# A change to a kernel

A Trainium2 kernel in raw Bass for eight cores. Each change is traced through the code before it is run; then its result is given, and at the end why.

## The reference

~~~python
import jax, jax.numpy as jnp
from jax import lax
import numpy as np
D_MODEL = 1024
BATCH = 16
SEQ = 2048
DEPTH = 2
N_MIXERS = 2
N_HGRN_LAYERS = (DEPTH + N_MIXERS - 1) // N_MIXERS
N_CONV_LAYERS = DEPTH // N_MIXERS
MEM_LEN = 256
HGRN_HEADS = 8
HGRN_DIM = D_MODEL // HGRN_HEADS
HGRN_CHUNK = 64
CONV_WIDTH = 31
XATTN_HEADS = 4
XATTN_DIM = D_MODEL // XATTN_HEADS
D_FF = 2816
RMS_EPS = 1e-6
LN_EPS = 1e-5
kernel_name = "hgrn2_conformer_conv_interleaved_macaron_memxattn"
def rms_norm(x, g):
    xf = x.astype(jnp.float32)
    y = xf * lax.rsqrt(jnp.mean(xf * xf, axis=-1, keepdims=True) + RMS_EPS)
    return (y * g.astype(jnp.float32)).astype(x.dtype)
def layer_norm(x, g, b):
    xf = x.astype(jnp.float32)
    mu = jnp.mean(xf, axis=-1, keepdims=True)
    var = jnp.mean(jnp.square(xf - mu), axis=-1, keepdims=True)
    y = (xf - mu) * lax.rsqrt(var + LN_EPS)
    return (y * g.astype(jnp.float32) + b.astype(jnp.float32)).astype(x.dtype)
def swiglu_ffn(h, w_in, w_out):
    gate, up = jnp.split(h @ w_in, 2, axis=-1)
    return (jax.nn.silu(gate) * up) @ w_out
def hgrn2_mixer(h, w_in, head_norm, w_out, lb):
    B, S, D = h.shape
    n_chunks = S // HGRN_CHUNK
    f32 = jnp.float32
    q, f, i, g = jnp.split(h @ w_in, 4, axis=-1)
    q = jax.nn.silu(q.astype(f32))
    ff = f.astype(f32)
    lbf = lb.astype(f32)
    log_forget = jnp.log(lbf + (1.0 - lbf) * jax.nn.sigmoid(ff))
    k = (1.0 - lbf) * jax.nn.sigmoid(-ff)
    v = i.astype(f32)
    def to_chunks(t):
        return t.reshape(B, n_chunks, HGRN_CHUNK, HGRN_HEADS, HGRN_DIM).transpose(1, 0, 3, 2, 4)
    causal = jnp.tril(jnp.ones((HGRN_CHUNK, HGRN_CHUNK), dtype=bool))
    def chunk_step(state, inp):
        qb, kb, vb, gb = inp
        G = jnp.cumsum(gb, axis=2)
        o_inter = jnp.einsum('bhtk,bhkv->bhtv', qb * jnp.exp(G), state)
        diff = G[:, :, :, None, :] - G[:, :, None, :, :]
        decay = jnp.exp(jnp.where(causal[None, None, :, :, None], diff, -jnp.inf))
        scores = jnp.einsum('bhtk,bhsk,bhtsk->bhts', qb, kb, decay)
        o_intra = jnp.einsum('bhts,bhsv->bhtv', scores, vb)
        G_last = G[:, :, -1:, :]
        k_dec = kb * jnp.exp(G_last - G)
        new_state = state * jnp.exp(G_last[:, :, 0, :, None]) + jnp.einsum('bhsk,bhsv->bhkv', k_dec, vb)
        return new_state, o_inter + o_intra
    state0 = jnp.zeros((B, HGRN_HEADS, HGRN_DIM, HGRN_DIM), f32)
    _, o = lax.scan(chunk_step, state0, (to_chunks(q), to_chunks(k), to_chunks(v), to_chunks(log_forget)))
    o = o.transpose(1, 0, 3, 2, 4).reshape(B, S, HGRN_HEADS, HGRN_DIM).astype(h.dtype)
    o = rms_norm(o, head_norm.reshape(HGRN_HEADS, HGRN_DIM)).reshape(B, S, D)
    o = o * jax.nn.silu(g)
    return o @ w_out
def conformer_conv_mixer(h, w_in, b_in, dw, dw_b, ln_g, ln_b, w_out, b_out):
    D = h.shape[-1]
    a, gate = jnp.split(h @ w_in + b_in, 2, axis=-1)
    u = a * jax.nn.sigmoid(gate)
    u = lax.conv_general_dilated(
        u, dw.astype(u.dtype)[:, None, :], window_strides=(1,),
        padding=[(CONV_WIDTH - 1, 0)],
        dimension_numbers=('NWC', 'WIO', 'NWC'), feature_group_count=D) + dw_b
    u = jax.nn.silu(layer_norm(u, ln_g, ln_b))
    return u @ w_out + b_out
def memory_cross_attention(h, mem_n, wq, wkv, wo):
    B, S, D = h.shape
    q = (h @ wq).reshape(B, S, XATTN_HEADS, XATTN_DIM)
    k, v = jnp.split(mem_n @ wkv, 2, axis=-1)
    k = k.reshape(B, MEM_LEN, XATTN_HEADS, XATTN_DIM)
    v = v.reshape(B, MEM_LEN, XATTN_HEADS, XATTN_DIM)
    s = jnp.einsum('bshd,bmhd->bhsm', q, k).astype(jnp.float32) * (XATTN_DIM ** -0.5)
    p = jax.nn.softmax(s, axis=-1).astype(v.dtype)
    o = jnp.einsum('bhsm,bmhd->bshd', p, v).reshape(B, S, D)
    return o @ wo
def setup_inputs(seed: int = 0) -> dict:
    key = jax.random.key(seed)
    ks = iter(jax.random.split(key, 40))
    D, F, L = D_MODEL, D_FF, DEPTH
    nA, nB = N_HGRN_LAYERS, N_CONV_LAYERS
    def w(shape, fan_in):
        return jax.random.normal(next(ks), shape, jnp.float32) * (fan_in ** -0.5)
    def gain(shape):
        return 1.0 + 0.02 * jax.random.normal(next(ks), shape, jnp.float32)
    def bias(shape):
        return 0.02 * jax.random.normal(next(ks), shape, jnp.float32)
    return {
        "x": jax.random.normal(next(ks), (BATCH, SEQ, D), jnp.float32),
        "mem": jax.random.normal(next(ks), (BATCH, MEM_LEN, D), jnp.float32),
        "ffn1_norm": gain((L, D)),
        "ffn1_w_in": w((L, D, 2 * F), D),
        "ffn1_w_out": w((L, F, D), F),
        "mix_norm": gain((L, D)),
        "hgrn_w_in": w((nA, D, 4 * D), D),
        "hgrn_head_norm": gain((nA, D)),
        "hgrn_w_out": w((nA, D, D), D),
        "hgrn_lb_logits": 0.1 * jax.random.normal(next(ks), (nA + 1, D), jnp.float32),
        "conv_w_in": w((nB, D, 2 * D), D),
        "conv_b_in": bias((nB, 2 * D)),
        "conv_dw": w((nB, CONV_WIDTH, D), CONV_WIDTH),
        "conv_dw_b": bias((nB, D)),
        "conv_ln_g": gain((nB, D)),
        "conv_ln_b": bias((nB, D)),
        "conv_w_out": w((nB, D, D), D),
        "conv_b_out": bias((nB, D)),
        "xattn_norm": gain((L, D)),
        "xattn_wq": w((L, D, D), D),
        "xattn_wkv": w((L, D, 2 * D), D),
        "xattn_wo": w((L, D, D), D),
        "ffn2_norm": gain((L, D)),
        "ffn2_w_in": w((L, D, 2 * F), D),
        "ffn2_w_out": w((L, F, D), F),
        "mem_norm": gain((D,)),
        "final_norm": gain((D,)),
    }
def reference(x, mem, ffn1_norm, ffn1_w_in, ffn1_w_out, mix_norm,
              hgrn_w_in, hgrn_head_norm, hgrn_w_out, hgrn_lb_logits,
              conv_w_in, conv_b_in, conv_dw, conv_dw_b, conv_ln_g, conv_ln_b, conv_w_out, conv_b_out,
              xattn_norm, xattn_wq, xattn_wkv, xattn_wo,
              ffn2_norm, ffn2_w_in, ffn2_w_out, mem_norm, final_norm):
    mem_n = rms_norm(mem, mem_norm)
    lower_bounds = jnp.cumsum(jax.nn.softmax(hgrn_lb_logits.astype(jnp.float32), axis=0), axis=0)
    h = x
    for layer in range(DEPTH):
        h = h + 0.5 * swiglu_ffn(rms_norm(h, ffn1_norm[layer]), ffn1_w_in[layer], ffn1_w_out[layer])
        hn = rms_norm(h, mix_norm[layer])
        j = layer // N_MIXERS
        if layer % N_MIXERS == 0:
            mixed = hgrn2_mixer(hn, hgrn_w_in[j], hgrn_head_norm[j], hgrn_w_out[j], lower_bounds[j])
        else:
            mixed = conformer_conv_mixer(hn, conv_w_in[j], conv_b_in[j], conv_dw[j], conv_dw_b[j],
                                         conv_ln_g[j], conv_ln_b[j], conv_w_out[j], conv_b_out[j])
        h = h + mixed.astype(h.dtype)
        h = h + memory_cross_attention(rms_norm(h, xattn_norm[layer]), mem_n,
                                       xattn_wq[layer], xattn_wkv[layer], xattn_wo[layer])
        h = h + 0.5 * swiglu_ffn(rms_norm(h, ffn2_norm[layer]), ffn2_w_in[layer], ffn2_w_out[layer])
    return rms_norm(h, final_norm)
~~~

## The kernel

This version passes the check below. Parts that the changes do not touch are left out, as marked.

~~~python
import numpy as np
import concourse.bass as bass
import concourse.mybir as mybir
from concourse.bass_utils import run_bass_kernel_spmd
F32 = mybir.dt.float32
BF16 = mybir.dt.bfloat16
AF = mybir.ActivationFunctionType
ALU = mybir.AluOpType
D = 1024
KC = 8
FF = 2816
FC = 22
# ... lines 13 to 19 left out
SILU = "silu_and_others"
# ... lines 21 to 29 left out
        self.lo = lo
class Prog:
# ... lines 32 to 50 left out
    def op(self, eng, fn, reads=(), writes=(), dma=False, d=None, nbytes=0, tbl=None, part=False, after=(), brk=False):
        idx = len(self.ops)
        deps = set(after)
        bank = None
        for k in reads:
            w = self.last_w.get(k)
            if w is not None:
                deps.add(w)
            if k[0] == "ps":
                bank = k[1]
                self.bank_ops.setdefault(bank, []).append(idx)
        for k in writes:
            w = self.last_w.get(k)
            if w is not None:
                deps.add(w)
            deps.update(self.readers.get(k, ()))
            if k[0] == "ps":
                bank = k[1]
                self.bank_ops.setdefault(bank, []).append(idx)
        deps.discard(idx)
        if d is None:
            d = {"pe": 216.0, "act": 600.0, "dve": 710.0, "pool": 1270.0, "sp": 60.0}[eng]
            if dma and eng == "pool":
                d = 950.0
        self.ops.append(dict(eng=eng, fn=fn, deps=deps, dma=dma, signal=False, d=d, bank=bank, nbytes=nbytes, tbl=tbl, part=part, brk=brk))
        for k in reads:
            self.readers.setdefault(k, set()).add(idx)
        for k in writes:
            self.last_w[k] = idx
            self.readers[k] = set()
        return idx
# ... lines 82 to 260 left out
    def emit(self, sems, dma_sems):
# ... lines 262 to 297 left out
        half = len(dma_sems) // 2
# ... lines 299 to 318 left out
        def run(eng_name, eng):
            waited = {}
            for i in order[eng_name]:
# ... lines 322 to 339 left out
                ins = o["fn"](eng)
# ... lines 341 to 352 left out
class ABuf:
    def __init__(self, arena, off_bytes, n, dtype):
        esz = 4 if dtype == F32 else 2
        assert off_bytes % 4 == 0
        nb = n * esz
        assert nb % 4 == 0
# ... lines 359 to 362 left out
        self.ap = a if dtype == F32 else a.bitcast(BF16)
        assert tuple(self.ap.shape) == (128, n), (self.ap.shape, n)
    def keys(self, lo=0, hi=None):
        hi = self.n if hi is None else hi
        b0 = self.off + lo * self.esz
        b1 = self.off + hi * self.esz
        return [("pg", i) for i in range(b0 // PG, (b1 - 1) // PG + 1)]
class Carver:
# ... lines 371 to 377 left out
    def take(self, n, dtype):
        esz = 4 if dtype == F32 else 2
        nb = (n * esz + PG - 1) // PG * PG
        assert self.off + nb <= self.nbytes, ("arena overflow", self.off, nb, self.nbytes)
        b = ABuf(self.arena, self.off, n, dtype)
        self.off += nb
        return b
def build(T=2048, NSEQ=2, stages=None, dump=None):
    NT = T // 128
    NB = T // 512
    ALL = ["ffn1_0", "mix_0", "xattn_0", "ffn2_0", "ffn1_1", "mix_1", "xattn_1", "ffn2_1", "final"]
    stages = ALL if stages is None else stages
    nc = bass.Bass("TRN2", target_bir_lowering=False)
    def din(name, shape):
        return nc.dram_tensor(name, list(shape), F32, kind="ExternalInput").ap()
    x_d = din("x", [NSEQ, T, D])
    mem_d = din("mem", [NSEQ, MEM, D])
    ffn_norm_d = [din("ffn1_norm", [2, D]), din("ffn2_norm", [2, D])]
    ffn_win_d = [din("ffn1_w_in", [2, FC, 128, 2048]), din("ffn2_w_in", [2, FC, 128, 2048])]
    ffn_wout_d = [din("ffn1_w_out", [2, FC, 128, D]), din("ffn2_w_out", [2, FC, 128, D])]
    mix_norm_d = din("mix_norm", [2, D])
    hg_win_d = din("hgrn_w_in", [KC, 128, 4 * KC * 128])
# ... lines 400 to 406 stand in the diff
    xa_wq_d = din("xattn_wq", [2, 2, 128, KC * 512])
    xa_wkv_d = din("xattn_wkv", [2, 4, 128, KC * 512])
    xa_wo_d = din("xattn_wo", [2, 2, 128, KC * 512])
    mem_norm_d = din("mem_norm", [D])
    fin_norm_d = din("final_norm", [D])
    y_d = nc.dram_tensor("y", [NSEQ, T, D], F32, kind="ExternalOutput").ap()
    dbg_d = nc.dram_tensor("dbg", [128, 8, 512], F32, kind="ExternalOutput").ap() if dump is not None else None
    HNT_B = KC * T * 2
    ARENA_B = HNT_B + 92 * 1024
    from contextlib import ExitStack
    es = ExitStack()
    with es:
        def sb(name, shape, dt):
            return es.enter_context(nc.sbuf_tensor(name, list(shape), dt))
        h = sb("h", [128, NT, D], F32)
        arena = sb("arena", [128, ARENA_B // 4], F32)
# ... lines 423 to 426 left out
        ones = sb("ones", [128, 128], BF16)
        maskT = sb("maskT", [128, 128], BF16)
        stat = sb("stat", [128, 3, 32], F32)
        vecs = sb("vecs", [128, 16, 8], F32)
# ... lines 431 to 434 left out
        ps = es.enter_context(nc.psum_tensor("ps", [128, 8, 512], F32))
# ... lines 436 to 438 left out
        P = Prog()
        CV = Carver(arena, ARENA_B)
        CV.base = HNT_B
        hnT_buf = ABuf(arena, 0, KC * T, BF16)
        hnT = hnT_buf.ap.rearrange("p (c t) -> p c t", t=T)
        identf_b = ABuf(arena, ARENA_B - 16384, 128, F32)
        onesf_b = ABuf(arena, ARENA_B - 16384 + 512, 128, F32)
        identf, onesf = identf_b.ap, onesf_b.ap
        memt_buf = ABuf(arena, ARENA_B - 8192, 2 * D, F32)
        memt = memt_buf.ap.rearrange("p (t d) -> p t d", d=D)
        V_L0, V_L1, V_HN, V_BA, V_BG, V_DWB, V_LNG, V_LNB, V_LB, V_NHO, V_MID, V_LHO = range(12)
        def psk(b):
            return [("ps", b)]
        def psb(b):
            return ps[:, b.i, :]
        def psb16(b):
            return ps[:, b.i, :].bitcast(BF16)
        def load_x_tile(sq, tt, after=()):
            return P.op("sp", lambda e: e.dma_start(out=h[:, tt, :], in_=x_d[sq, tt * 128:(tt + 1) * 128, :]), writes=[("h", tt)], dma=True, nbytes=1 << 19, after=after)
# ... lines 458 to 461 left out
        P.op("pool", lambda e: e.tensor_copy(out=ones[:], in_=onesf[:]), reads=onesf_b.keys(), writes=["ones"], d=280)
# ... lines 463 to 466 left out
        def load_gain(slot, src, after=()):
# ... lines 468 to 476 left out
        def norm_stats(src_tile_ap, col, rkeys):
            P.op("act", lambda e: e.activation(out=junk[:], in_=src_tile_ap, func=AF.Square, accum_out=stat[:, 0, col:col + 1]), reads=rkeys, writes=[("ss", col), "junk"], d=1250)
        def rstd_of(c0, n, key):
            P.op("pool", lambda e: e.tensor_scalar(out=stat[:, 1, c0:c0 + n], in0=stat[:, 0, c0:c0 + n], scalar1=1.0 / D, scalar2=RMS_EPS, op0=ALU.mult, op1=ALU.add), reads=[("ss", c) for c in range(c0, c0 + n)], writes=[("sd", key)], d=200)
            P.op("pool", lambda e: e.tensor_tensor(out=stat[:, 2, c0:c0 + n], in0=stat[:, 1, c0:c0 + n], in1=mhalf[:, 0:n], op=ALU.pow), reads=[("sd", key), "mhalf"], writes=[("rstd", key)], d=800)
        def begin_norm(gain_src, after=()):
# ... lines 483 to 492 left out
        def norm_block(blk, g, skip_rstd=False):
            if not skip_rstd:
                block_rstd(blk)
            for tt in range(blk * 4, blk * 4 + 4):
# ... lines 497 to 504 left out
                if eng == "act":
                    fn = lambda e, tt=tt, b=b: e.activation(out=hnT[:, :, tt * 128:(tt + 1) * 128], in_=psb16(b).rearrange("p (c t) -> p c t", t=128), func=AF.Copy)
                else:
                    fn = lambda e, tt=tt, b=b: e.tensor_copy(out=hnT[:, :, tt * 128:(tt + 1) * 128], in_=psb16(b).rearrange("p (c t) -> p c t", t=128))
# ... lines 509 to 524 left out
        def wload(dst_ap, src_ap, wkeys, after=()):
            return P.op("pool", lambda e: e.dma_start(out=dst_ap, in_=src_ap), writes=wkeys, dma=True, nbytes=int(np.prod(dst_ap.shape)) * 4, after=after)
# ... lines 527 to 592 left out
        def emit_ffn(which, layer, hook, F=None):
# ... lines 594 to 605 left out
            def add(bank, s, o):
# ... lines 607 to 709 left out
        def emit_xattn(layer, hook):
# ... lines 711 to 722 left out
            rB = [CV.take(512, F32) for _ in range(2)]
# ... lines 724 to 735 left out
            for i in range(4):
                wv = wkv[i % 2].ap.rearrange("p (k n) -> p k n", n=512)
                if i < 2:
                    for c4 in range(4):
                        b = P.bank()
                        for k in range(KC):
                            P.op("pe", lambda e, b=b, k=k, c4=c4, wv=wv: e.matmul(ps[:, b.i, 0:MEM], lhsT=wv[:, k, c4 * 128:(c4 + 1) * 128], rhs=memnT[:, k, :], start=(k == 0), stop=(k == KC - 1)),
                                 reads=wkv[i % 2].keys() + ["memnT"], writes=psk(b), d=110)
                        P.op("act", lambda e, b=b, c=i * 4 + c4: e.activation(out=kTv[:, c, :], in_=ps[:, b.i, 0:MEM], func=AF.Copy, scale=float(256 ** -0.5)), reads=psk(b), writes=kT.keys())
                else:
                    for mt in range(2):
                        b = P.bank()
                        for k in range(KC):
                            P.op("pe", lambda e, b=b, k=k, mt=mt, wv=wv: e.matmul(psb(b), lhsT=memnT[:, k, mt * 128:(mt + 1) * 128], rhs=wv[:, k, :], start=(k == 0), stop=(k == KC - 1)),
                                 reads=wkv[i % 2].keys() + ["memnT"], writes=psk(b))
                        P.op("dve", lambda e, b=b, mt=mt, i=i: e.tensor_copy(out=vv[:, mt, (i - 2) * 512:(i - 1) * 512], in_=psb(b)), reads=psk(b), writes=vsb.keys())
                if i + 2 < 4:
                    load_kvblk(i + 2)
            for hf in range(2):
                wload(wov[:, hf], wo_d[hf].rearrange("p (k n) -> p k n", n=512), wo.keys(hf * KC * 512, (hf + 1) * KC * 512))
            xi = [0]
            def qproj(blk):
                for c in range(KC):
                    b = P.bank()
                    for k in range(KC):
                        P.op("pe", lambda e, b=b, k=k, c=c: e.matmul(psb(b), lhsT=wqv[:, c // 4, k, (c % 4) * 128:(c % 4 + 1) * 128], rhs=hnT[:, k, blk * 512:(blk + 1) * 512], start=(k == 0), stop=(k == KC - 1)),
                             reads=wq.keys() + hnT_keys(blk), writes=psk(b))
                    if c % 2 == 0:
                        P.op("act", lambda e, b=b, c=c: e.activation(out=qTv[:, c, :], in_=psb(b), func=AF.Copy), reads=psk(b), writes=qT.keys(c * 512, (c + 1) * 512))
                    else:
                        P.op("dve", lambda e, b=b, c=c: e.tensor_copy(out=qTv[:, c, :], in_=psb(b)), reads=psk(b), writes=qT.keys(c * 512, (c + 1) * 512))
            def woproj(blk):
                for t4 in range(4):
                    tt = blk * 4 + t4
                    for half in range(2):
                        b = P.bank()
                        for c in range(KC):
                            P.op("pe", lambda e, b=b, c=c, t4=t4, half=half: e.matmul(psb(b), lhsT=oTv[:, c, t4 * 128:(t4 + 1) * 128], rhs=wov[:, half, c, :], start=(c == 0), stop=(c == KC - 1)),
                                 reads=oT.keys() + wo.keys(), writes=psk(b))
                        add_to_h(tt, half, b)
            pend_hook = [None]
            qproj(0)
            for blk in range(NB):
                def scores(hh, xs):
                    ev = expT[xs].ap.rearrange("p (t n) -> p t n", n=512)
                    for mt in range(2):
                        b = P.bank()
                        for j in range(2):
                            c = 2 * hh + j
                            P.op("pe", lambda e, b=b, j=j, c=c, mt=mt: e.matmul(psb(b), lhsT=kTv[:, c, mt * 128:(mt + 1) * 128], rhs=qTv[:, c, :], start=(j == 0), stop=(j == 1)),
                                 reads=kT.keys() + qT.keys(c * 512, (c + 1) * 512), writes=psk(b))
                        P.op("act", lambda e, b=b, mt=mt, ev=ev: e.activation(out=ev[:, mt, :], in_=psb(b), func=AF.Exp), reads=psk(b), writes=expT[xs].keys(mt * 512, (mt + 1) * 512), tbl=LNEXP)
                def attend(hh, xs):
                    ev = expT[xs].ap.rearrange("p (t n) -> p t n", n=512)
                    bd = P.bank()
                    for mt in range(2):
                        P.op("pe", lambda e, bd=bd, mt=mt, ev=ev: e.matmul(psb(bd), lhsT=ones[:], rhs=ev[:, mt, :], start=(mt == 0), stop=(mt == 1)),
                             reads=expT[xs].keys() + ["ones"], writes=psk(bd))
                    P.op("act", lambda e, bd=bd, xs=xs: e.activation(out=rB[xs].ap, in_=psb(bd), func=AF.Ln), reads=psk(bd), writes=rB[xs].keys(), tbl=LNEXP)
                    P.op("act", lambda e, xs=xs: e.activation(out=rB[xs].ap, in_=rB[xs].ap, func=AF.Exp, scale=-1.0), reads=rB[xs].keys(), writes=rB[xs].keys(), tbl=LNEXP)
                    for j in range(2):
                        c = 2 * hh + j
                        b = P.bank()
                        for mt in range(2):
                            P.op("pe", lambda e, b=b, c=c, mt=mt, ev=ev: e.matmul(psb(b), lhsT=vv[:, mt, c * 128:(c + 1) * 128], rhs=ev[:, mt, :], start=(mt == 0), stop=(mt == 1)),
                                 reads=vsb.keys() + expT[xs].keys(), writes=psk(b))
                        P.op("dve", lambda e, b=b, c=c, xs=xs: e.tensor_tensor(out=oTv[:, c, :], in0=psb(b), in1=rB[xs].ap, op=ALU.mult), reads=psk(b) + rB[xs].keys(), writes=oT.keys(c * 512, (c + 1) * 512))
                scores(0, 0)
                for hh in range(4):
                    if hh + 1 < 4:
                        scores(hh + 1, (hh + 1) % 2)
                    attend(hh, hh % 2)
                if blk + 1 < NB:
                    qproj(blk + 1)
                if pend_hook[0] is not None:
                    hook(pend_hook[0])
                    pend_hook[0] = None
                woproj(blk)
                if hasattr(hook, "pre"):
                    hook.pre(blk)
                pend_hook[0] = blk
# ... lines 817 to 860 stand in the diff
            gslot[0] += 1
            load_gain(g, cv_bout_d[0])
            def bout_add(tt):
# ... lines 864 to 889 stand in the diff
                    for (bb, a) in ((bg, 1), (ba, 0)):
                        for k in range(KC):
                            P.op("pe", lambda e, bb=bb, a=a, k=k, blk=blk: e.matmul(psb(bb), lhsT=v[:, a, k, :], rhs=hnT[:, k, blk * 512:(blk + 1) * 512], start=(k == 0), stop=(k == KC - 1)),
                                 reads=wi[c % 2].keys() + hnT_keys(blk), writes=psk(bb))
                    s = us[(c * NB + blk) % 3]
# ... lines 895 to 919 stand in the diff
                    step = NBK if NB == 1 else NBK // 2
                    for h0 in range(0, NBK, step):
                        P.op("dve", lambda e, h0=h0: e.transpose(out=u2[c].ap[:, h0 * 32:(h0 + step) * 32].rearrange("p (b n) -> p b n", n=32), in_=src()[:, h0:h0 + step, :]),
                             reads=psk(b), writes=u2[c].keys(h0 * 32, (h0 + step) * 32), d=33.4 * step + 160)
                else:
                    for blk in range(NB):
                        for a in range(2):
# ... lines 927 to 939 stand in the diff
                glu(c)
                for tt in range(c * NT // KC, (c + 1) * NT // KC):
                    bout_add(tt)
# ... lines 943 to 955 stand in the diff
            P.op("dve", lambda e: e.scalar_tensor_tensor(out=lnv.ap[0:NP_, :], in0=ps[0:NP_, bq.i, :], scalar=1.0 / D, in1=lnv.ap[0:NP_, :], op0=ALU.mult, op1=ALU.subtract), reads=psk(bq) + lnv.keys(), writes=lnv.keys())
            P.op("act", lambda e: e.activation(out=lnv.ap[0:NP_, :], in_=lnv.ap[0:NP_, :], func=AF.Ln, bias=LN_EPS), reads=lnv.keys(), writes=lnv.keys(), tbl=LNEXP)
            P.op("act", lambda e: e.activation(out=lnv.ap[0:NP_, :], in_=lnv.ap[0:NP_, :], func=AF.Exp, scale=-0.5), reads=lnv.keys(), writes=lnv.keys(), tbl=LNEXP)
            def outp(blk):
                o = blk % 2
                rows = slice(32 * blk, 32 * (blk + 1))
                bm = P.bank()
# ... lines 963 to 983 stand in the diff
                outp(blk)
                if blk > 0:
                    hook(blk - 1)
            hook(NB - 1)
        def emit_hgrn(hook, mid=None):
            CV.reset()
            HG = 4
            wi = [CV.take(KC * 512, BF16) for _ in range(2)]
            wo = [CV.take(D, BF16) for _ in range(HG)]
            ogT = [[CV.take(512, BF16) for _ in range(NB)] for _ in range(HG)]
            SQ, TH, LF, G, W, rsB = [[CV.take(512, F32) for _ in range(2)] for _ in range(6)]
            gs, qg, kg, vt, scT, kgt, Sb, sqo = [[CV.take(512, BF16) for _ in range(2)] for _ in range(8)]
            rmask = CV.take(512, F32)
            P.op("pool", lambda e: e.memset(rmask.ap, 1.0), writes=rmask.keys(), d=500)
            P.op("pool", lambda e: e.memset(rmask.ap.rearrange("p (c t) -> p c t", t=128)[:, :, 0:1], 0.0), reads=rmask.keys(), writes=rmask.keys(), d=100)
            def load_head(hd):
                s = hd % 2
                v = wi[s].ap.rearrange("p (a k n) -> p a k n", a=4, n=128)
                for a in (1, 0, 3, 2):
                    wload(v[:, a], hg_win_d[hd][:, a * KC * 128:(a + 1) * KC * 128].rearrange("p (k n) -> p k n", n=128), wi[s].keys(a * KC * 128, (a + 1) * KC * 128))
            def load_wo(hd):
                wload(wo[hd % HG].ap, hg_wout_d[0][hd * 128:(hd + 1) * 128, :], wo[hd % HG].keys())
            def ch(buf):
                return buf.ap.rearrange("p (t n) -> p t n", n=128)
            def proj(i, hd, blk):
# ... lines 1009 to 1011 left out
                def grp(a):
                    bb = P.bank()
                    for k in range(KC):
                        P.op("pe", lambda e, bb=bb, a=a, k=k: e.matmul(psb(bb), lhsT=v[:, a, k, :], rhs=hnT[:, k, blk * 512:(blk + 1) * 512], start=(k == 0), stop=(k == KC - 1)),
                             reads=wi[s].keys(a * KC * 128, (a + 1) * KC * 128) + hnT_keys(blk), writes=psk(bb))
                    return bb
                bf = grp(1)
                P.op("act", lambda e: e.activation(out=TH[u].ap, in_=psb(bf), func=AF.Tanh, scale=-0.5), reads=psk(bf), writes=TH[u].keys(), tbl=SILU)
                bq = grp(0)
                P.op("act", lambda e: e.activation(out=SQ[u].ap, in_=psb(bq), func=AF.Silu), reads=psk(bq), writes=SQ[u].keys(), tbl=SILU)
                bgt = grp(3)
                P.op("act", lambda e: e.activation(out=gs[u].ap, in_=psb(bgt), func=AF.Silu), reads=psk(bgt), writes=gs[u].keys(), tbl=SILU)
                bv = P.bank()
                for t4 in range(4):
                    for k in range(KC):
                        P.op("pe", lambda e, t4=t4, k=k: e.matmul(ps[:, bv.i, t4 * 128:(t4 + 1) * 128], lhsT=hnT[:, k, blk * 512 + t4 * 128:blk * 512 + (t4 + 1) * 128], rhs=v[:, 2, k, :], start=(k == 0), stop=(k == KC - 1)),
                             reads=wi[s].keys(2 * KC * 128, 3 * KC * 128) + hnT_keys(blk), writes=psk(bv), d=61)
                P.op("dve", lambda e: e.tensor_copy(out=vt[u].ap, in_=psb(bv)), reads=psk(bv), writes=vt[u].keys())
                P.op("act", lambda e: e.activation(out=LF[u].ap, in_=TH[u].ap, func=AF.Ln, scale=vecs[:, V_NHO, hd:hd + 1], bias=vecs[:, V_MID, hd:hd + 1]), reads=TH[u].keys() + [("vec", V_NHO), ("vec", V_MID)], writes=LF[u].keys(), tbl=LNEXP, d=800)
                P.op("dve", lambda e: e.tensor_tensor_scan(out=G[u].ap, data0=rmask.ap, data1=LF[u].ap, initial=0.0, op0=ALU.mult, op1=ALU.add), reads=LF[u].keys() + rmask.keys(), writes=G[u].keys(), d=1260)
                P.op("act", lambda e: e.activation(out=LF[u].ap, in_=G[u].ap, func=AF.Exp), reads=G[u].keys(), writes=LF[u].keys(), tbl=LNEXP)
                P.op("act", lambda e: e.activation(out=G[u].ap, in_=G[u].ap, func=AF.Exp, scale=-1.0, bias=vecs[:, V_LHO, hd:hd + 1]), reads=G[u].keys() + [("vec", V_LHO)], writes=G[u].keys(), tbl=LNEXP, d=690)
                P.op("pool", lambda e: e.tensor_tensor(out=qg[u].ap, in0=SQ[u].ap, in1=LF[u].ap, op=ALU.mult), reads=SQ[u].keys() + LF[u].keys(), writes=qg[u].keys())
                P.op("dve", lambda e: e.scalar_tensor_tensor(out=kg[u].ap, in0=TH[u].ap, scalar=1.0, in1=G[u].ap, op0=ALU.add, op1=ALU.mult), reads=TH[u].keys() + G[u].keys(), writes=kg[u].keys(), d=820)
                P.op("pool", lambda e: e.tensor_copy(out=egl[:, i % 4, :], in_=LF[u].ap[:, 127::128]), reads=LF[u].keys(), writes=[("egl", i % 4)], d=200)
            def rec(i, hd, blk):
                u = i % 2
                bkt = P.bank()
                for c in range(4):
                    cs = slice(c * 128, (c + 1) * 128)
                    P.op("pe", lambda e, cs=cs: e.transpose(out=psb16(bkt)[:, cs], in_=kg[u].ap[:, cs], identity=ident[:]), reads=kg[u].keys() + ["ident"], writes=psk(bkt), d=61)
                P.op("act", lambda e: e.activation(out=kgt[u].ap, in_=psb16(bkt)[:, 0:512], func=AF.Copy), reads=psk(bkt), writes=kgt[u].keys())
                bsc = P.bank()
                for c in range(4):
                    cs = slice(c * 128, (c + 1) * 128)
                    P.op("pe", lambda e, cs=cs: e.matmul(ps[:, bsc.i, cs], lhsT=kg[u].ap[:, cs], rhs=qg[u].ap[:, cs], start=True, stop=True), reads=kg[u].keys() + qg[u].keys(), writes=psk(bsc), d=61)
                P.op("dve", lambda e: e.tensor_tensor(out=ch(scT[u]), in0=ps[:, bsc.i, :].rearrange("p (t n) -> p t n", n=128), in1=maskT[:, None, :].to_broadcast([128, 4, 128]), op=ALU.mult), reads=psk(bsc) + ["maskT"], writes=scT[u].keys())
                bds = P.bank()
                for c in range(4):
                    cs = slice(c * 128, (c + 1) * 128)
                    P.op("pe", lambda e, c=c, cs=cs: e.matmul(ps[:, bds.i, cs], lhsT=kgt[u].ap[:, cs], rhs=ch(vt[u])[:, c, :], start=True, stop=True), reads=kgt[u].keys() + vt[u].keys(), writes=psk(bds), d=61)
                for c in range(4):
                    cs = slice(c * 128, (c + 1) * 128)
                    if blk == 0 and c == 0:
                        P.op("dve", lambda e, c=c, cs=cs: e.tensor_copy(out=ch(W[u])[:, c, :], in_=ps[:, bds.i, cs]), reads=psk(bds), writes=W[u].keys(0, 128), d=290)
# ... lines 1057 to 1071 left out
                bs = P.bank()
# ... lines 1073 to 1136 left out
        P.op("sp", lambda e: e.dma_start(out=vecs[:, 0:8, :], in_=vec_d.rearrange("p (v c) -> p v c", c=8)), writes=[("vec", v) for v in range(8)], dma=True, nbytes=1 << 15, after=(w2,) if early else ())
        P.op("dve", lambda e: e.tensor_tensor(out=vecs[:, V_LB, :], in0=vecs[:, V_L0, :], in1=vecs[:, V_L1, :], op=ALU.subtract), reads=[("vec", V_L0), ("vec", V_L1)], writes=[("vec", V_LB)])
        P.op("act", lambda e: e.activation(out=vecs[:, V_LB, :], in_=vecs[:, V_LB, :], func=AF.Sigmoid), reads=[("vec", V_LB)], writes=[("vec", V_LB)], tbl=SIGM)
        P.op("dve", lambda e: e.tensor_scalar(out=vecs[:, V_NHO, :], in0=vecs[:, V_LB, :], scalar1=0.5, scalar2=-0.5, op0=ALU.mult, op1=ALU.add), reads=[("vec", V_LB)], writes=[("vec", V_NHO)], d=100)
        P.op("dve", lambda e: e.tensor_scalar(out=vecs[:, V_MID, :], in0=vecs[:, V_LB, :], scalar1=0.5, scalar2=0.5, op0=ALU.mult, op1=ALU.add), reads=[("vec", V_LB)], writes=[("vec", V_MID)], d=100)
        P.op("act", lambda e: e.activation(out=vecs[:, V_LHO, :], in_=vecs[:, V_NHO, :], func=AF.Ln, scale=-1.0), reads=[("vec", V_NHO)], writes=[("vec", V_LHO)], tbl=LNEXP, d=200)
        for sq_i in range(NSEQ):
# ... lines 1144 to 1167 left out
            if not seq_stages:
                hk = tail_hook_factory()
                for blk in range(NB):
                    hk(blk)
            else:
                g0 = g_first if early and sq_i == 0 else begin_norm(seq_stages[0][0])
                for blk in range(NB):
                    norm_block(blk, g0)
                for i, (gsrc, emit_fn) in enumerate(seq_stages):
                    if i + 1 < len(seq_stages):
# ... lines 1178 to 1181 left out
                        def hk_pre(blk, pre_done=pre_done):
                            block_rstd(blk)
                            pre_done.add(blk)
# ... lines 1185 to 1197 left out
            run("dve", e)
        @block.gpsimd
        def _(e):
            run("pool", e)
        @block.tensor
        def _(e):
            run("pe", e)
        build.stats = P.stats
    return nc
_PASS = ["mem", "ffn1_norm", "ffn2_norm", "mix_norm", "hgrn_w_out", "conv_b_out", "xattn_norm", "mem_norm", "final_norm"]
def conv_toeplitz(dw):
    pad = np.concatenate([dw, np.zeros((1, D), dw.dtype)], axis=0)
    s = np.arange(32)[:, None]
    t = np.arange(32)[None, :]
# ... lines 1212 to 1219 stand in the diff
    a["conv_w_in"] = np.ascontiguousarray(w.transpose(3, 1, 2, 0, 4)).reshape(KC, 128, 2 * KC * 128)
    w = np.asarray(inputs["conv_w_out"], dtype=np.float32)[0].reshape(KC, 128, 2, 512)
    a["conv_w_out"] = np.ascontiguousarray(w.transpose(2, 1, 0, 3)).reshape(2, 128, KC * 512)
    for f in ("ffn1", "ffn2"):
        w = np.asarray(inputs[f + "_w_in"], dtype=np.float32).reshape(2, 2, 4, 128, 2, FC, 128)
        w = w.transpose(0, 5, 3, 4, 1, 2, 6).reshape(2, FC, 128, 4, 512)
        a[f + "_w_in"] = np.ascontiguousarray(w[:, :, :, (0, 1, 3, 2)]).reshape(2, FC, 128, 2048)
        a[f + "_w_out"] = np.ascontiguousarray(np.asarray(inputs[f + "_w_out"], dtype=np.float32)).reshape(2, FC, 128, D)
    w = np.asarray(inputs["hgrn_w_in"], dtype=np.float32)[0].reshape(KC, 128, 4, KC, 128)
    a["hgrn_w_in"] = np.ascontiguousarray(w.transpose(3, 1, 2, 0, 4)).reshape(KC, 128, 4 * KC * 128)
    for n, m in (("xattn_wq", 2), ("xattn_wkv", 4), ("xattn_wo", 2)):
        w = np.asarray(inputs[n], dtype=np.float32).reshape(2, KC, 128, m, 512)
        a[n] = np.ascontiguousarray(w.transpose(0, 3, 2, 1, 4)).reshape(2, m, 128, KC * 512)
    v = [inputs["hgrn_lb_logits"][0], inputs["hgrn_lb_logits"][1], inputs["hgrn_head_norm"][0], inputs["conv_b_in"][0][:D],
         inputs["conv_b_in"][0][D:], inputs["conv_dw_b"][0], inputs["conv_ln_g"][0], inputs["conv_ln_b"][0]]
    v = np.stack([np.asarray(q, dtype=np.float32).reshape(KC, 128) for q in v])
    a["vecs_in"] = np.ascontiguousarray(v.transpose(2, 0, 1)).reshape(128, 64)
    a["conv_tp"] = conv_toeplitz(np.asarray(inputs["conv_dw"], dtype=np.float32)[0])
    return a
def kernel(**inputs):
    arrs = host_inputs(inputs)
    B, T, _ = arrs["x"].shape
    nseq = B // N_CORES
    nc = build(T=T, NSEQ=nseq)
    in_maps = []
    for c in range(N_CORES):
        m = dict(arrs)
        m["x"] = np.ascontiguousarray(arrs["x"][c * nseq:(c + 1) * nseq])
        m["mem"] = np.ascontiguousarray(arrs["mem"][c * nseq:(c + 1) * nseq])
        in_maps.append(m)
    res = run_bass_kernel_spmd(nc, in_maps, core_ids=list(range(N_CORES)))
    return np.concatenate([r["y"] for r in res.results], axis=0).astype(np.float32)
~~~

## The check

Each version is built for the chip and then run in the instruction-level simulator with its race detector on. The run must end, and the outputs must be finite and agree with the reference within bounds. A version can fail by a data race, a semaphore race, a deadlock, NaN or inf, wrong values, a read of memory that it has not written, or a refusal by the build. The simulator fills memory that was never written with NaN and refuses most reads of bytes that still belong to an earlier tile.

## Change 1, to the kernel above

~~~diff
--- before.py
+++ after.py
@@ -400,7 +400,7 @@
     vec_d = din("vecs_in", [128, 64])
     hg_wout_d = din("hgrn_w_out", [1, D, D])
     cv_win_d = din("conv_w_in", [KC, 128, 2 * KC * 128])
-    cv_tp_d = din("conv_tp", [2 * KC, 128, 16 * 2 * 32])
+    cv_tp_d = din("conv_tp", [4 * KC, 128, 8 * 2 * 128])
     cv_wout_d = din("conv_w_out", [2, 128, KC * 512])
     cv_bout_d = din("conv_b_out", [1, D])
     xa_norm_d = din("xattn_norm", [2, D])
@@ -817,44 +817,47 @@
             hook(pend_hook[0])
         def emit_conv(hook):
             NBK = T // 32
-            W0 = HNT_B
-            NW = 5
-            U2 = W0
-            UP = U2 + NW * 8192
-            EX = UP + 4 * 4352
-            CP = EX + 16384
-            US = CP + 4096
-            WI = US + 3072
-            SB = WI + 8192
-            assert SB + 4096 <= ARENA_B
+            RL = NBK + 2
+            NW = 7
+            UPB = 4352
+            WI = HNT_B
+            US = WI + 8192
+            UP0 = US + 3072
+            UP1 = UP0 + UPB
+            EX = UP1 + UPB
+            NEX = 3
+            SB = EX + NEX * 4096
+            U2 = SB + 4096
+            assert U2 + NW * 8192 <= ARENA_B
             def at(pos, n, dt):
                 return ABuf(arena, pos, n, dt)
-            uP = [at(UP + i * 4352, (NBK + 1) * 32, BF16) for i in range(4)]
-            ex = [at(EX + i * 8192, 16 * 2 * 128, BF16) for i in range(2)]
-            cp = [at(CP + i * 2048, 16 * 2 * 32, BF16) for i in range(2)]
+            uP = [at(p, 32 * RL, BF16) for p in (UP0, UP1)]
+            ex = [at(EX + i * 4096, 8 * 2 * 128, BF16) for i in range(NEX)]
             us = [at(US + i * 1024, 512, BF16) for i in range(3)]
             wi = [at(WI + i * 4096, 2 * KC * 128, BF16) for i in range(2)]
-            u2b = [at(SB + i * 1024, 512, BF16) for i in range(2)]
-            sq = [at(SB + 2048 + i * 1024, 512, BF16) for i in range(2)]
-            wout = [at(WI, KC * 512, BF16), at(UP + 4352, KC * 512, BF16)]
-            yT = [at(EX + i * 8192, KC * 512, BF16) for i in range(2)]
-            rstdB = [at(UP + 3 * 4352 + i * 2048, 512, F32) for i in range(2)]
-            nrm = [at(CP, 512, F32), at(CP + 2048, 512, F32), at(US, 512, F32)]
+            sb4 = [at(SB + i * 1024, 512, BF16) for i in range(4)]
+            wout = [at(WI, KC * 512, BF16), at(US, KC * 512, BF16)]
+            yE = at(EX, KC * 512, BF16)
+            def yTv(o, c, lo, hi):
+                if o == 1:
+                    return yE.ap[:, c * 512 + lo:c * 512 + hi], yE.keys(c * 512 + lo, c * 512 + hi)
+                r, b0 = 4 + c // 2, T - 1024 + c % 2 * 512
+                return hnT[:, r, b0 + lo:b0 + hi], hnT_buf.keys(r * T + b0 + lo, r * T + b0 + hi)
             lnm = at(SB, 512, F32)
             lnv = at(SB + 2048, 512, F32)
             u2 = [at(U2 + c * 8192, T, F32) for c in range(NW)]
             hF = ABuf(arena, 0, KC * T // 2, F32)
             hFv = hF.ap.rearrange("p (c t) -> p c t", t=T // 2)
+            def hv(r, blk):
+                return hFv[:, r:r + 2, blk * 256:(blk + 1) * 256], [k for q in (r, r + 1) for k in hF.keys(q * T // 2 + blk * 256, q * T // 2 + (blk + 1) * 256)]
             def u2v(c, blk):
                 if c < NW:
                     return u2[c].ap[:, blk * 512:(blk + 1) * 512].rearrange("p (a n) -> p a n", n=256)
-                r = 2 * (c - NW)
-                return hFv[:, r:r + 2, blk * 256:(blk + 1) * 256]
+                return hv(2 * (c - NW), blk)[0]
             def u2k(c, blk):
                 if c < NW:
                     return u2[c].keys(blk * 512, (blk + 1) * 512)
-                r = 2 * (c - NW)
-                return [k for q in (r, r + 1) for k in hF.keys(q * T // 2 + blk * 256, q * T // 2 + (blk + 1) * 256)]
+                return hv(2 * (c - NW), blk)[1]
             def pair(ap):
                 return ap.rearrange("p (a n) -> p a n", n=256)
             g = gslot[0] % 2
@@ -864,26 +867,19 @@
                 P.op("pool", lambda e: e.tensor_tensor(out=h[:, tt, :], in0=h[:, tt, :], in1=gB[:, g, :], op=ALU.add), reads=[("h", tt), ("gB", g)], writes=[("h", tt)], d=2360)
             def load_wi(c):
                 wload(wi[c % 2].ap, cv_win_d[c], wi[c % 2].keys())
-            def load_cp(i):
-                wload(cp[i % 2].ap, cv_tp_d[i], cp[i % 2].keys())
-            def expand(i):
-                s = i % 2
-                ev = ex[s].ap.rearrange("p (m n) -> p m n", n=128)
-                cv = cp[s].ap.rearrange("p (m n) -> p m n", n=32)
-                for q in range(4):
-                    qs = slice(q * 32, (q + 1) * 32)
-                    P.op("dve", lambda e, qs=qs: e.tensor_copy(out=ev[qs, :, qs], in_=cv[qs, :, :]), reads=cp[s].keys(), writes=ex[s].keys(), d=400)
+            def load_ex(n):
+                if n < 4 * KC:
+                    wload(ex[n % NEX].ap, cv_tp_d[n], ex[n % NEX].keys())
             load_wi(0)
             load_wi(1)
-            load_cp(0)
-            load_cp(1)
-            for s in range(2):
-                P.op("pool", lambda e, s=s: e.memset(ex[s].ap.bitcast(F32), 0.0), writes=ex[s].keys(), d=2000)
-            for i in range(4):
-                P.op("pool", lambda e, i=i: e.memset(uP[i].ap[:, 0:32], 0.0), writes=uP[i].keys(0, 32), d=80)
+            for n in range(NEX):
+                load_ex(n)
+            for i in range(2):
+                P.op("pool", lambda e, i=i: e.memset(uP[i].ap.rearrange("p (j b) -> p j b", b=RL)[:, :, 0:1], 0.0), writes=uP[i].keys(), d=130)
             def glu(c):
                 v = wi[c % 2].ap.rearrange("p (a k n) -> p a k n", a=2, n=128)
-                up = uP[c % 4]
+                up = uP[c % 2]
+                upv = up.ap.rearrange("p (j b) -> p b j", b=RL)
                 for blk in range(NB):
                     bg = P.bank()
                     ba = P.bank()
@@ -895,25 +891,22 @@
                     P.op("act", lambda e, bg=bg, s=s: e.activation(out=s.ap, in_=psb(bg), func=AF.Sigmoid, bias=vecs[:, V_BG, c:c + 1]), reads=psk(bg) + [("vec", V_BG)], writes=s.keys(), tbl=SIGM, d=690)
                     P.op("dve", lambda e, ba=ba, s=s: e.scalar_tensor_tensor(out=s.ap, in0=psb(ba), scalar=vecs[:, V_BA, c:c + 1], in1=s.ap, op0=ALU.add, op1=ALU.mult),
                          reads=psk(ba) + s.keys() + [("vec", V_BA)], writes=s.keys(), d=750)
-                    P.op("dve", lambda e, blk=blk, s=s: e.transpose(out=up.ap[:, 32 + blk * 512:32 + (blk + 1) * 512], in_=s.ap),
-                         reads=s.keys(), writes=up.keys(32 + blk * 512, 32 + (blk + 1) * 512), d=710)
+                    P.op("dve", lambda e, blk=blk, s=s: e.transpose(out=upv[:, 1 + blk * 16:1 + (blk + 1) * 16, :], in_=s.ap.rearrange("p (b n) -> p b n", n=32)),
+                         reads=s.keys(), writes=up.keys() + [("upb", c % 2, blk)], d=710)
             bs = P.bank(lo=4)
             bq = P.bank(lo=4)
             def conv(c):
                 b = P.bank(n=4)
-                up = uP[c % 4]
-                for hf in range(2):
-                    i = 2 * c + hf
-                    s = i % 2
-                    expand(i)
-                    if i + 2 < 2 * KC:
-                        load_cp(i + 2)
+                up = uP[c % 2]
+                for qd in range(4):
+                    s = (4 * c + qd) % NEX
                     ev = ex[s].ap.rearrange("p (j w n) -> p j w n", w=2, n=128)
-                    for jj in range(16):
-                        j = hf * 16 + jj
+                    for jj in range(8):
+                        j = qd * 8 + jj
                         for w in range(2):
-                            P.op("pe", lambda e, jj=jj, j=j, w=w, ev=ev: e.matmul(ps[:, b.i + j * NBK // 512, j * NBK % 512:j * NBK % 512 + NBK], lhsT=ev[:, jj, w, :], rhs=up.ap[:, (1 - w) * 32 + j:(1 - w) * 32 + j + (NBK - 1) * 32 + 1:32], start=(w == 0), stop=(w == 1)),
-                                 reads=ex[s].keys() + up.keys(), writes=psk(b), d=62, brk=(jj == 0 and w == 0))
+                            P.op("pe", lambda e, jj=jj, j=j, w=w, ev=ev: e.matmul(ps[:, b.i + j * NBK // 512, j * NBK % 512:j * NBK % 512 + NBK], lhsT=ev[:, jj, w, :], rhs=up.ap[:, j * RL + 1 - w:j * RL + 1 - w + NBK], start=(w == 0), stop=(w == 1)),
+                                 reads=ex[s].keys() + up.keys(), writes=psk(b), d=30, brk=(jj == 0 and w == 0))
+                    load_ex(4 * c + qd + NEX)
                 def src():
                     return ps[:, b.i:b.i + 4, :].rearrange("p a n -> p (a n)")[:, 0:32 * NBK].rearrange("p (j b) -> p b j", b=NBK)
                 if c < NW:
@@ -927,13 +920,12 @@
                             h0 = blk * 16 + a * 8
                             P.op("dve", lambda e, h0=h0, a=a, blk=blk: e.transpose(out=u2v(c, blk)[:, a, :].rearrange("p (b n) -> p b n", n=32), in_=src()[:, h0:h0 + 8, :]),
                                  reads=psk(b), writes=u2k(c, blk), d=400)
-                for blk in range(NB):
-                    d = (c * NB + blk) % 2
-                    P.op("act", lambda e, d=d, blk=blk: e.activation(out=pair(u2b[d].ap), in_=u2v(c, blk), func=AF.Identity, bias=vecs[:, V_DWB, c:c + 1]), reads=u2k(c, blk) + [("vec", V_DWB)], writes=u2b[d].keys(), d=690)
-                    P.op("act", lambda e, d=d, blk=blk: e.activation(out=pair(sq[d].ap), in_=u2v(c, blk), func=AF.Square, bias=vecs[:, V_DWB, c:c + 1]), reads=u2k(c, blk) + [("vec", V_DWB)], writes=sq[d].keys(), d=690)
-                    for bb, sr in ((bs, u2b[d]), (bq, sq[d])):
-                        P.op("pe", lambda e, bb=bb, sr=sr, blk=blk: e.matmul(ps[32 * blk:32 * (blk + 1), bb.i, :], lhsT=ones[:, 0:32], rhs=sr.ap, start=(c == 0), stop=(c == KC - 1)),
-                             reads=sr.keys() + ["ones"], writes=psk(bb))
+                for fn, bb in ((AF.Identity, bs), (AF.Square, bq)):
+                    for blk in range(NB):
+                        P.op("act", lambda e, blk=blk, fn=fn: e.activation(out=pair(sb4[blk].ap), in_=u2v(c, blk), func=fn, bias=vecs[:, V_DWB, c:c + 1]), reads=u2k(c, blk) + [("vec", V_DWB)], writes=sb4[blk].keys(), d=710)
+                    for blk in range(NB):
+                        P.op("pe", lambda e, bb=bb, blk=blk: e.matmul(ps[32 * blk:32 * (blk + 1), bb.i, :], lhsT=ones[:, 0:32], rhs=sb4[blk].ap, start=(c == 0), stop=(c == KC - 1)),
+                             reads=sb4[blk].keys() + ["ones"], writes=psk(bb), d=100)
             def do_glu(c):
                 if 0 < c < KC - 1:
                     load_wi(c + 1)
@@ -943,13 +935,10 @@
             do_glu(0)
             for c in range(1, KC):
                 do_glu(c)
-                if c - 1 < NW:
-                    conv(c - 1)
+                conv(c - 1)
             wload(wout[0].ap, cv_wout_d[0], wout[0].keys())
-            for c in range(min(NW, KC - 1), KC):
-                conv(c)
-                if c == KC - 2:
-                    wload(wout[1].ap, cv_wout_d[1], wout[1].keys())
+            conv(KC - 1)
+            wload(wout[1].ap, cv_wout_d[1], wout[1].keys())
             NP_ = 32 * NB
             P.op("act", lambda e: e.activation(out=lnm.ap[0:NP_, :], in_=ps[0:NP_, bs.i, :], func=AF.Copy, scale=1.0 / D), reads=psk(bs), writes=lnm.keys())
             P.op("dve", lambda e: e.tensor_tensor(out=lnv.ap[0:NP_, :], in0=lnm.ap[0:NP_, :], in1=lnm.ap[0:NP_, :], op=ALU.mult), reads=lnm.keys(), writes=lnv.keys(), d=600)
@@ -963,21 +952,26 @@
                 br = P.bank()
                 for sr, bb in ((lnm, bm), (lnv, br)):
                     P.op("pe", lambda e, sr=sr, bb=bb: e.matmul(psb(bb), lhsT=avg32[rows, :].to_broadcast([32, 128]), rhs=sr.ap[rows, :], start=True, stop=True), reads=sr.keys() + ["avg32"], writes=psk(bb), d=870)
-                P.op("act", lambda e: e.activation(out=rstdB[o].ap, in_=psb(br), func=AF.Copy), reads=psk(br), writes=rstdB[o].keys())
-                yv = yT[o].ap.rearrange("p (c n) -> p c n", n=512)
+                rB, rBk = hv(2, blk)
+                P.op("act", lambda e: e.activation(out=rB, in_=pair(psb(br)), func=AF.Copy), reads=psk(br), writes=rBk)
                 for c in range(KC):
-                    n = nrm[c % 3]
-                    P.op("dve", lambda e, c=c, n=n: e.scalar_tensor_tensor(out=pair(n.ap), in0=u2v(c, blk), scalar=vecs[:, V_DWB, c:c + 1], in1=pair(psb(bm)), op0=ALU.add, op1=ALU.subtract),
-                         reads=u2k(c, blk) + psk(bm) + [("vec", V_DWB)], writes=n.keys(), d=1100)
-                    P.op("pool", lambda e, n=n: e.tensor_tensor(out=n.ap, in0=n.ap, in1=rstdB[o].ap, op=ALU.mult), reads=n.keys() + rstdB[o].keys(), writes=n.keys(), d=1500)
-                    P.op("act", lambda e, c=c, n=n: e.activation(out=yv[:, c, :], in_=n.ap, func=AF.Silu, scale=vecs[:, V_LNG, c:c + 1], bias=vecs[:, V_LNB, c:c + 1]), reads=n.keys() + [("vec", V_LNG), ("vec", V_LNB)], writes=yT[o].keys(c * 512, (c + 1) * 512), tbl=SILU, d=780)
+                    yc, yk = yTv(o, c, 0, 512)
+                    n, nk = u2v(c, blk), u2k(c, blk)
+                    P.op("dve", lambda e, c=c, n=n: e.scalar_tensor_tensor(out=n, in0=n, scalar=vecs[:, V_DWB, c:c + 1], in1=pair(psb(bm)), op0=ALU.add, op1=ALU.subtract),
+                         reads=nk + psk(bm) + [("vec", V_DWB)], writes=nk, d=750)
+                    if blk == 0 and c % 2 == 0:
+                        P.op("dve", lambda e, n=n: e.tensor_tensor(out=n, in0=n, in1=rB, op=ALU.mult), reads=nk + rBk, writes=nk, d=700)
+                    else:
+                        P.op("pool", lambda e, n=n: e.tensor_tensor(out=n, in0=n, in1=rB, op=ALU.mult), reads=nk + rBk, writes=nk, d=1300)
+                    P.op("act", lambda e, c=c, n=n, yc=yc: e.activation(out=pair(yc), in_=n, func=AF.Silu, scale=vecs[:, V_LNG, c:c + 1], bias=vecs[:, V_LNB, c:c + 1]), reads=nk + [("vec", V_LNG), ("vec", V_LNB)], writes=yk, tbl=SILU, d=800)
                 outs = [(t4, half) for t4 in range(4) for half in range(2)]
                 banks = {q: P.bank() for q in outs}
                 steps = [(c, q) for c in range(KC) for q in outs] if blk == 0 else [(c, q) for q in outs for c in range(KC)]
                 for c, (t4, half) in steps:
                     b = banks[(t4, half)]
-                    P.op("pe", lambda e, b=b, c=c, t4=t4, half=half: e.matmul(psb(b), lhsT=yv[:, c, t4 * 128:(t4 + 1) * 128], rhs=wout[half].ap[:, c * 512:(c + 1) * 512], start=(c == 0), stop=(c == KC - 1)),
-                         reads=yT[o].keys(c * 512, (c + 1) * 512) + wout[half].keys(), writes=psk(b))
+                    ya, yk = yTv(o, c, t4 * 128, (t4 + 1) * 128)
+                    P.op("pe", lambda e, b=b, c=c, half=half, ya=ya: e.matmul(psb(b), lhsT=ya, rhs=wout[half].ap[:, c * 512:(c + 1) * 512], start=(c == 0), stop=(c == KC - 1)),
+                         reads=yk + wout[half].keys(), writes=psk(b))
                 for t4, half in outs:
                     add_to_h(blk * 4 + t4, half, banks[(t4, half)])
             for blk in range(NB):
@@ -1212,8 +1206,11 @@
     tap = np.stack([CW - 1 - (t - s), CW - 1 - (t + 32 - s)])
     tap = np.where((tap >= 0) & (tap < CW), tap, CW)
     w = pad[tap]
-    w = w.reshape(2, 32, 32, KC, 4, 2, 16)
-    return np.ascontiguousarray(w.transpose(3, 5, 4, 1, 6, 0, 2)).reshape(2 * KC, 128, 16 * 2 * 32)
+    w = w.reshape(2, 32, 32, KC, 4, 4, 8).transpose(3, 5, 4, 1, 6, 0, 2)
+    e = np.zeros((KC, 4, 4, 32, 8, 2, 4, 32), dw.dtype)
+    for q in range(4):
+        e[:, :, q, :, :, :, q, :] = w[:, :, q]
+    return e.reshape(4 * KC, 128, 8 * 2 * 128)
 def host_inputs(inputs):
     a = {k: np.ascontiguousarray(np.asarray(inputs[k], dtype=np.float32)) for k in ["x"] + _PASS}
     w = np.asarray(inputs["conv_w_in"], dtype=np.float32)[0].reshape(KC, 128, 2, KC, 128)
~~~

### Trace

1. Hunks in order.
 - `cv_tp_d` becomes `[32, 128, 2048]`.
 - `emit_conv` gets a new arena layout: `RL`, `NW=7`, two `uP`, three `ex`, four `sb4`, `yTv`, `hv`. `cp`, `nrm`, `rstdB` and `u2b`/`sq` go.
 - `expand` is replaced by `load_ex`, and the memset becomes strided.
 - `glu` transposes into a strided `upv`.
 - `conv` runs four quarters of 8 values of `j` with a contiguous `rhs`.
 - The statistics run in two passes over `sb4`.
 - The glu/conv order and the `wout` loads change.
 - `outp` works in place in `u2v`, with rstd in `hv(2, blk)` and y in `yTv`.
 - `conv_toeplitz` builds the block-diagonal form on the host.

2. Space, T=2048. HNT_B = 32768 and ARENA_B = 32768+94208 = 126976.
 - WI 32768, US 40960, UP0 44032, UP1 48384, EX 52736, SB 52736+12288 = 65024, U2 69120.
 - The end is 69120+57344 = 126464, so the assert holds with 512 bytes left.
 - `uP` takes 32*66*2 = 4224 bytes of 4352. Offsets are multiples of 4. Starts such as 48384 may not fall on a page, but `keys` rounds outward, which only adds dependencies on earlier ops.

3. Host weights. `pad[tap]` has axes (w, s, t, D), and D splits into (KC, q, qd, jj) with channel c*128+q*32+qd*8+jj. `transpose(3,5,4,1,6,0,2)` gives (KC, qd, q, s, jj, w, t). `e[:, :, q, :, :, :, q, :]` has shape (8,4,32,8,2,32), the shape of `w[:, :, q]`. Row index is q*32+s and column is q*32+t, the same diagonal blocks that `expand` wrote. The reshape gives 32 x 128 x 2048, equal to the declared input and to one `ex` buffer. Off-diagonal entries come as zeros from the DMA, so the removed memset of `ex` leaves nothing unwritten. The F32 to BF16 cast goes through `wload` on the pool queue, where the Trainium skill's DMA page allows casts.

4. `ex` rotation. Loads 0, 1, 2 fill slots 0, 1, 2. Conv 0 quarter 0 reads slot 0, then `load_ex(3)` writes slot 0. Quarter 3 has n=3, slot 0: correct. Conv 3 quarter 2 has n=14, slot 2, and was filled by `load_ex(11+3)`. The last has n=31, slot 1, loaded after n=28, slot 1. Calls with n>=32 do nothing. The load is recorded after the matmuls that read the slot, so the reader edges order it.

5. `uP` layout. Is every read column written? `upv` has b with step 1 and j with step 66. Block blk writes b = 1+16*blk to 16+16*blk, so 1..64 in all. The memset writes b=0 for each j. Reads start at `j * RL + 1 - w` and take 64: w=0 reads 1..64, w=1 reads 0..63. The highest is 31*66+64 = 2110, inside 2112. Column 65 is never written and never read. Zeros at b=0 survive reuse, since glu never writes there.

6. Operands of the new transpose. Output is `[128,16,32]` with steps (1, 66), input `[128,16,32]` contiguous, both BF16 in SBUF. The kept PSUM transpose already feeds such a 3-D pattern on its input side; the Trainium skill does not state a contiguity rule for the output. Elements map as before: partition = time in block, j = channel. No printed rule is violated, but this stays the least certain operand.

7. Two `uP` instead of four. Order is glu(1), conv(0), glu(2), conv(1). glu(2) writes `uP[0]` after conv(0) has been recorded as its reader: a WAR edge. Each transpose writes all of `up.keys()`, so the four chain by WAW, and the first follows the pool memset. conv depends on the last of them and through it on all. The extra `("upb", ...)` key has no printed reader.

8. PSUM of conv. Quarter qd covers j=8qd..8qd+7, at 64 columns each exactly one bank of four. start on w=0 clears the bank's bits, and w=1 on the same columns follows at once. Slices already finished are not accumulated again, so the clear is harmless. `brk` falls only on jj==0, w==0, between pairs; its handling is left out.

9. Statistics. Identity fills `sb4[0..3]`, four matmuls into quadrants of `bs`, then Square rewrites `sb4` behind those reads by page keys. Each blk uses its own 32-partition quadrant, so start at c=0 clears only its own bits, and sums over c stay intact.

10. Does conv 7 overwrite hnT too early? `u2v(7, blk)` is `hv(0, blk)`, rows 0 and 1. All glu calls, 7 included, precede it in record order, and `reads` include `hnT_keys(blk)`. The definition of `hnT_keys` is left out. conv(6) now goes to `u2[6]`, outside hnT, so running it after glu(7) needs no more care.

11. `wout`. `wout[0]` covers WI after glu(7). `wout[1]` covers 40960..49152: `us`, `uP[0]` and 768 bytes of `uP[1]`. conv(7) reads `uP[1]`; the load stands after conv(7), and the page keys include those bytes. `yE` lies at 52736..60928, over `ex[0]` and `ex[1]`, past all their reads.

12. y in hnT. For o=0, c=0..7 gives rows 4..7 and columns 1024..2047, eight disjoint 512-column pieces. rstd takes rows 2-3, u2 of c=7 rows 0-1: no overlap. Hooks: hook(0) after outp(1) writes columns 0..511; hook(1) after outp(2) columns 512..1023; hook(2) and hook(3) come after outp(3), whose y is in `yE`. outp(2) has used columns 1024..2047 before that. rstd and u2 of blk sit in columns blk*512..+511, rewritten only by hook(blk), later. Exact hook bodies are partly left out.

13. In-place chain. STT, multiply and Silu read and write `nk` in order. rB is local to each `outp` call, so late lambdas see the right block. Shapes are all `[128,2,256]`; `pair(yc)` matches. GpSimd sees only SBUF operands, and the DVE STT has one PSUM input.

14. Banks in outp(0): bm, br and eight outputs make ten. br is freed by the copy and bm by the STT of c=7, and neither waits on an output matmul, since y writes for blk 0 wait on none. No cycle arises.

15. Weighing: no fault was found in layout, weights, rotation or lifetimes. The riskiest access is y and rstd inside hnT while hooks refill it; `b0 = T - 1024 + ...` with hook(blk - 1) after outp(blk) closes it. The strided transpose output and the unseen key helper hold the remaining doubt. The version is expected to pass.

Verdict before the run: it passes the check (chance of passing: 86 in 100).

### Result

The version passed the check.

## Why change 1 passed

A near version gave wrong values:

~~~text
output 0 (16, 2048, 1024): relative error 2.833e-02 (under 2e-2 is asked for); farthest at (11, 350, 491): 2.076716661453247 for 1.573319911956787
~~~

From that version to this one:

~~~diff
--- before.py
+++ after.py
@@ -838,6 +838,9 @@
             sb4 = [at(SB + i * 1024, 512, BF16) for i in range(4)]
             wout = [at(WI, KC * 512, BF16), at(US, KC * 512, BF16)]
+            yE = at(EX, KC * 512, BF16)
             def yTv(o, c, lo, hi):
-                r, b0 = 4 + c // 2, o * (T // 2) * (NB // 4) + c % 2 * 512
+                if o == 1:
+                    return yE.ap[:, c * 512 + lo:c * 512 + hi], yE.keys(c * 512 + lo, c * 512 + hi)
+                r, b0 = 4 + c // 2, T - 1024 + c % 2 * 512
                 return hnT[:, r, b0 + lo:b0 + hi], hnT_buf.keys(r * T + b0 + lo, r * T + b0 + hi)
             lnm = at(SB, 512, F32)
~~~

The most fragile place is y stored inside `hnT` while hooks refill it for the next stage. For `T = 2048`, blocks 0 and 2 (`o = 0`) put y in rows 4 to 7 at `T - 1024 + c % 2 * 512`, columns 1024 to 2047. Blocks 1 and 3 use `yE`. `hook(0)` runs after `outp(1)` and fills columns 0 to 511, and `hook(1)` after `outp(2)` fills 512 to 1023. The last two blocks' columns are refilled only after `outp(3)`, so no y write lands on a finished block.

The near version computed `o * (T // 2) * (NB // 4) + c % 2 * 512`, which gives columns 0 to 1023 for `o = 0`. There `outp(2)` wrote its y over rows 4 to 7 of the columns 0 to 511 that `hook(0)` had just normalised. The next stage then read finite but foreign values for block 0. The key tracking orders these accesses in record order, so this is an overwrite in program order and no race. The message fits: its farthest element is at token 350, inside block 0. The 2.833e-02 is its relative error for output 0. The rule comes from the code: data that a hook leaves in `hnT` must outlive every later `outp`.

On a chip. No chip run of this version is shown, and a pass in the simulator leaves that open.

The trace in hindsight. The forecast was right. Step 12 decided it: it placed y for `o = 0` in columns 1024 to 2047 and set the hooks' columns against the order `outp(blk)`, `hook(blk - 1)`. The near version's error at token 350 confirms that this is the live risk. One phrase of step 13 is false: the Silu reads `nk` but writes `yk`, so only the `scalar_tensor_tensor` and the multiply work in place. The order that the step draws from it still holds. The recounted figures hold: end of arena use at 126464 of 126976, highest `uP` column read 2110 of 2112, and 768 bytes of `uP[1]` under `wout[1]`. The pass settles for the checker the doubt of step 6 about the strided transpose output. Steps 8, 10 and 12 leaned in part on left-out lines: the handling of `brk`, `hnT_keys`, and the hook bodies.

To carry over. When scratch data is placed inside a buffer that per-block hooks refill for the next stage, list for each block the columns that the scratch writes and the columns already refilled. Dependency keys order such an overwrite but do not prevent it.
